# A change to a kernel

A Trainium2 kernel in raw Bass for eight cores. Each change is traced through the code before it is run; then its result is given, and at the end why.

## The inputs

From the reference program:

~~~python
D_MODEL = 1024
BATCH = 4
SEQ = 4096
DEPTH = 1
C_CONV = D_MODEL
CONV_WIDTH = 31
POOL_WINDOWS = (2, 4, 8, 16)
N_POOL_GROUPS = len(POOL_WINDOWS)
C_POOL = D_MODEL
POOL_GROUP = C_POOL // N_POOL_GROUPS
N_BRANCHES = 2
D_FF = 4 * D_MODEL
IN_COLS = 2 * C_CONV + C_POOL + N_BRANCHES * D_MODEL
RMS_EPS = 1e-6
LN_EPS = 1e-5
kernel_name = "hybrid_conv_pool_gated_block"
def setup_inputs(seed: int = 0) -> dict:
    key = jax.random.key(seed)
    ks = jax.random.split(key, 20)
    f32 = jnp.float32
    nrm = lambda k, shape, s: jax.random.normal(k, shape, f32) * s
    return {
        "x": jax.random.normal(ks[0], (BATCH, SEQ, D_MODEL), f32),
        "mix_pre_g": 1.0 + nrm(ks[1], (D_MODEL,), 0.05),
        "w_in": nrm(ks[2], (D_MODEL, IN_COLS), D_MODEL ** -0.5),
        "dw_kernel": nrm(ks[3], (CONV_WIDTH, C_CONV), CONV_WIDTH ** -0.5),
        "dw_bias": nrm(ks[4], (C_CONV,), 0.02),
        "conv_ln_g": 1.0 + nrm(ks[5], (C_CONV,), 0.05),
        "conv_ln_b": nrm(ks[6], (C_CONV,), 0.02),
        "w_conv_out": nrm(ks[7], (C_CONV, D_MODEL), C_CONV ** -0.5),
        "pool_w": nrm(ks[8], (N_POOL_GROUPS, POOL_GROUP, POOL_GROUP), POOL_GROUP ** -0.5),
        "pool_scale": 1.0 + nrm(ks[9], (C_POOL,), 0.1),
        "w_pool_out": nrm(ks[10], (C_POOL, D_MODEL), C_POOL ** -0.5),
        "w_o": nrm(ks[11], (D_MODEL, D_MODEL), D_MODEL ** -0.5),
        "mix_post_g": 1.0 + nrm(ks[12], (D_MODEL,), 0.05),
        "mlp_pre_g": 1.0 + nrm(ks[13], (D_MODEL,), 0.05),
        "w_ff1": nrm(ks[14], (D_MODEL, D_FF), D_MODEL ** -0.5),
        "w_ff2": nrm(ks[15], (D_FF, D_MODEL), D_FF ** -0.5),
        "mlp_post_g": 1.0 + nrm(ks[16], (D_MODEL,), 0.05),
    }
~~~

## The kernel

This version passes the check below.

~~~python
import numpy as np
from contextlib import ExitStack
import concourse.bass as bass
import concourse.mybir as mybir
from concourse.bass_utils import run_bass_kernel_spmd
F32 = mybir.dt.float32
BF16 = mybir.dt.bfloat16
AF = mybir.ActivationFunctionType
ALU = mybir.AluOpType
H = 32
NT = 2048
TT = H + NT
DM = 1024
NCORES = 8
RMS_EPS = 1e-6
LN_EPS = 1e-5
POOL_W = (2, 4, 8, 16)
ZW = NT + 512
OFF_U, U_N = 0, 8 * NT
OFF_Z, Z_N = OFF_U + U_N, 8 * ZW
OFF_R, R_N = OFF_Z + Z_N, 8 * NT
OFF_S, S_N = OFF_R + R_N, 3 * 8192
OFF_C, C_N = OFF_S + S_N, 13824
ARENA_N = OFF_C + C_N
class KB:
    ENG = ("pe", "act", "dve", "pool", "sp")
    N_DMA_SEM = 16
    def __init__(self, nc):
        self.nc = nc
        self.q = {e: [] for e in self.ENG}
        self.count = {e: 0 for e in self.ENG}
        self.last_write = {}
        self.readers = {}
        self.waited = {e: {} for e in self.ENG}
        self.dma_val = [0] * self.N_DMA_SEM
        self.dma_next = 0
        self.n_sw = 0
        self.ranges = {}
        self.over = {}
    def reg(self, name, *pieces):
        self.ranges[name] = pieces
        self.over[name] = []
        for n2, p2 in self.ranges.items():
            if n2 != name and any(a < c + d and c < a + b for a, b in pieces for c, d in p2):
                self.over[name].append(n2)
                self.over[n2].append(name)
    def disjoint(self, names):
        for n in names:
            self.over[n] = [m for m in self.over[n] if m not in names]
    def _need(self, eng, ev, waits):
        sk, v = ev
        if sk == "pe" and eng == "pe":
            return
        if self.waited[eng].get(sk, 0) >= v:
            return
        self.waited[eng][sk] = v
        waits[sk] = max(waits.get(sk, 0), v)
    def _clobbers(self, w):
        return [n for n in self.over.get(w, ()) if n in self.last_write or n in self.readers]
    def op(self, eng, fn, reads=(), writes=(), dma=False, after=()):
        waits = {}
        for ev in after:
            self._need(eng, ev, waits)
        writes = list(writes)
        extra = []
        for w in writes:
            extra.extend(self._clobbers(w))
        for r in reads:
            ev = self.last_write.get(r)
            if ev is not None:
                self._need(eng, ev, waits)
            if isinstance(r, tuple) and r[0] == "ps":
                for ev in self.readers.get(r, ()):
                    if ev[0] != eng:
                        self._need(eng, ev, waits)
        for w in writes + extra:
            ev = self.last_write.get(w)
            if ev is not None:
                self._need(eng, ev, waits)
            for ev in self.readers.get(w, ()):
                self._need(eng, ev, waits)
        if dma and eng == "pool":
            ev = (("w", self.n_sw), 16)
            self.n_sw += 1
        elif dma:
            slot = self.dma_next
            self.dma_next = (self.dma_next + 1) % self.N_DMA_SEM
            if self.dma_val[slot] > 0:
                self._need(eng, (("d", slot), self.dma_val[slot]), waits)
            self.dma_val[slot] += 16
            ev = (("d", slot), self.dma_val[slot])
        else:
            self.count[eng] += 1
            ev = (eng, self.count[eng])
        self.q[eng].append((waits, fn, ev, dma))
        for w in writes:
            self.last_write[w] = ev
            self.readers[w] = []
        for w in extra:
            self.last_write.pop(w, None)
            self.readers.pop(w, None)
        for r in reads:
            self.readers.setdefault(r, []).append(ev)
        return ev
    def final_wait(self, eng, resources):
        waits = {}
        for r in resources:
            ev = self.last_write.get(r)
            if ev is not None:
                self._need(eng, ev, waits)
        self.q[eng].append((waits, None, None, False))
    def emit(self, sems, block):
        deco = {"pe": block.tensor, "act": block.scalar, "dve": block.vector,
                "pool": block.gpsimd, "sp": block.sync}
        needed = {e: set() for e in self.ENG}
        for e in self.ENG:
            for waits, fn, ev, dma in self.q[e]:
                for sk, v in waits.items():
                    if sk in needed:
                        needed[sk].add(v)
        rank = {e: {v: i + 1 for i, v in enumerate(sorted(needed[e]))} for e in self.ENG}
        for e in self.ENG:
            items = self.q[e]
            def body(h, items=items):
                for waits, fn, ev, dma in items:
                    for sk, v in waits.items():
                        h.wait_ge(sems[sk], rank[sk][v] if sk in rank else v)
                    if fn is None:
                        continue
                    inst = fn(h)
                    if dma:
                        inst.then_inc(sems[ev[0]], 16)
                    elif ev[1] in rank[ev[0]]:
                        inst.then_inc(sems[ev[0]], 1)
            deco[e](body)
def build_program():
    nc = bass.Bass("TRN2", target_bir_lowering=False)
    def din(name, shape):
        return nc.dram_tensor(name, shape, F32, kind="ExternalInput").ap()
    xh = din("xh", [TT, DM])
    w_in = din("w_in", [DM, 5120])
    w_conv_out = din("w_conv_out", [DM, DM])
    pool_wt = din("pool_wt", [4, 256, 256])
    w_pool_out = din("w_pool_out", [DM, DM])
    w_o = din("w_o", [DM, DM])
    w_ff1 = din("w_ff1", [DM, 4096])
    w_ff2 = din("w_ff2", [4096, DM])
    vecs = din("vecs", [128, 24])
    gbd = din("gb", [5, DM])
    identd = din("ident", [128, 128])
    pmd = din("pm", [128, 4 * 304])
    convw = din("convw", [8, 128, 16 * 3 * 128])
    out = nc.dram_tensor("out", [NT, DM], F32, kind="ExternalOutput").ap()
    hal = nc.dram_tensor("hal", [2, H, 512], BF16, kind="Internal").ap()
    with ExitStack() as es:
        T = lambda name, shape, dt: es.enter_context(nc.sbuf_tensor(name, shape, dt))
        arena = T("arena", [128, ARENA_N], BF16)
        uth = T("uth", [128, 8, H], BF16)
        xb = T("xb", [128, 3, DM], BF16)
        gb = T("gbt", [128, 2, DM], F32)
        tmpA = T("tmpA", [128, 4, 512], F32)
        sm = T("sm", [128, 48], F32)
        bst = T("bst", [128, 16, 12], F32)
        mv = T("mv", [128, 16, 2], F32)
        rsd = T("rsd", [128, 2, 16], F32)
        epst = T("epst", [128, 2], F32)
        vec = T("vec", [128, 24], F32)
        identb = T("identb", [128, 128], BF16)
        pmb = T("pmb", [128, 4, 304], BF16)
        UH = gb[:, 0, 128:256].bitcast(BF16).rearrange("p (h m g) -> p h m g", h=2, m=2)
        junk = T("junkb", [128, DM], BF16)
        ps = es.enter_context(nc.psum_tensor("ps", [128, 8, 512], F32))
        kb = KB(nc)
        def aview(off, cnt, **dims):
            v = arena[:, off:off + cnt]
            if dims:
                names = list(dims)
                pat = "p (" + " ".join(names) + ") -> p " + " ".join(names)
                v = v.rearrange(pat, **{k: dims[k] for k in names[:-1]})
            return v
        uT = aview(OFF_U, U_N, k=8, t=NT)
        zt = aview(OFF_Z, Z_N, k=8, t=ZW)
        ru = aview(OFF_R, R_N, k=8, t=NT)
        S = [aview(OFF_S + i * 8192, 8192, k=8, n=1024) for i in range(3)]
        wp = aview(OFF_R, 8192, k=8, n=1024)
        ptm = aview(OFF_R + 8192, 8 * 1024, b=8, n=1024)
        pth = aview(OFF_C + 12288, 1024)
        xs = aview(OFF_C, 6 * 2048).bitcast(F32).rearrange("p (b n) -> p b n", b=6)
        UTt = [aview(OFF_C + b * 2304, 2304, g=16, m=144) for b in range(2)]
        Wc = [aview(OFF_C + 4608 + b * 3072, 3072, g=8, d=3, n=128) for b in range(3)]
        wgc = aview(OFF_C, 8192, k=8, n=1024)
        XT_OFF = [OFF_C + 8192, OFF_C + 10240, OFF_S + 4096, OFF_S + 6144]
        xt = [aview(o, 2048).bitcast(F32) for o in XT_OFF]
        t3v = [[aview(XT_OFF[0], 2048, r=16, m=128)], [aview(XT_OFF[1], 2048, r=16, m=128)],
               [xb[:, 0:2, :].rearrange("p b (r m) -> p (b r) m", m=128)],
               [xb[:, 2, :].rearrange("p (r m) -> p r m", m=128), aview(OFF_C + 12288, 1024, r=8, m=128)]]
        hT = aview(OFF_S, 4096, k=8, t=512)
        pwf = arena[:, OFF_Z:OFF_Z + Z_N].bitcast(F32).rearrange("p (k t) -> p k t", k=8)[:, :, 0:256]
        pws = xb[:, 0:2, :].rearrange("p b (k n) -> p (b k) n", k=4)
        def reg_cols(name, off, row, c0, n):
            kb.reg(name, *[(off + k * row + c0, n) for k in range(8)])
        for j in range(16):
            reg_cols(("ut", j), OFF_U, NT, 128 * j, 128)
        kb.reg("uT", (OFF_U, U_N))
        for b in range(4):
            for k in range(8):
                kb.reg(("z", b, k), (OFF_Z + k * ZW + 512 * (b + 1), 512))
                kb.reg(("m1", b, k), (OFF_Z + k * ZW + 512 * b, 512))
        kb.reg("pwf", *[(OFF_Z + k * ZW, 512) for k in range(8)])
        for h in range(4):
            kb.reg(("wp", h), *[(OFF_R + k * 1024 + h * 256, 256) for k in range(8)])
        for c in range(4):
            kb.reg(("pth", c), (OFF_C + 12288 + 256 * c, 256))
        for b in range(8):
            kb.reg(("ptm", b), (OFF_R + 8192 + b * 1024, 1024))
        for h in range(2):
            for r in range(16):
                kb.reg(("utm", h, r), (OFF_R + 4 * h * NT, 4 * NT))
        for cc in range(8):
            kb.reg(("um", cc), (OFF_R + cc * NT, NT))
            for q in range(4):
                kb.reg(("cv", cc, q), (OFF_R + cc * NT, NT))
            kb.reg(("s", cc), (OFF_R + cc * NT, NT))
        for h in range(2):
            kb.reg(("wglu", h), *[(OFF_S + h * 8192 + k * 1024, 512) for k in range(8)])
            kb.reg(("wglu2", h), *[(OFF_S + h * 8192 + k * 1024 + 512, 512) for k in range(8)])
        kb.reg("wgp", (OFF_S, 8192))
        kb.reg("wco", (OFF_S + 8192, 8192))
        kb.reg("wo", (OFF_S + 16384, 8192))
        for k in range(8):
            kb.reg(("w2", k), (OFF_S + 16384 + k * 1024, 1024))
        for b in range(6):
            kb.reg(("xs", b), (OFF_C + b * 2048, 2048))
        for b in range(2):
            kb.reg(("UT", b), (OFF_C + b * 2304, 2304))
            kb.reg(("UTh", b), (OFF_C + b * 2304, 2304))
            kb.disjoint([("UT", b), ("UTh", b)])
        for b in range(3):
            kb.reg(("Wc", b), (OFF_C + 4608 + b * 3072, 3072))
        kb.reg("wgc", (OFF_C, 8192))
        for b in range(4):
            kb.reg(("xt", b), (XT_OFF[b], 2048))
            kb.reg(("hT", b), (OFF_S, 4096))
        kb.disjoint([("hT", b) for b in range(4)])
        kb.reg(("t3", 0, 0), (XT_OFF[0], 2048))
        kb.reg(("t3", 1, 0), (XT_OFF[1], 2048))
        kb.reg(("t3", 3, 1), (OFF_C + 12288, 1024))
        kb.reg(("t3", 2, 0), (ARENA_N, 2048))
        kb.reg(("t3", 3, 0), (ARENA_N + 2048, 1024))
        for b in range(3):
            kb.reg(("xb", b), (ARENA_N + b * 1024, 1024))
        kb.reg(("gb", 0), (ARENA_N + 4096, 2048))
        for h in range(2):
            kb.reg(("UH", h), (ARENA_N + 4096 + 256 + 128 * h, 128))
        for h in range(2):
            for mh in range(2):
                kb.reg(("uhx", h, mh), (ARENA_N + 4096 + 128 * h, 128))
            kb.disjoint([("uhx", h, 0), ("uhx", h, 1)])
        for h in range(2):
            kb.reg(("xth", h), (XT_OFF[1] + h * 1024, 1024))
        kb.disjoint([("utm", h, r) for h in range(2) for r in range(16)])
        kb.disjoint([("cv", cc, q) for cc in range(8) for q in range(4)])
        def ff1_base(c):
            return (OFF_U if c % 2 == 0 else OFF_R) + (c // 2) * 512
        def ff1_view(c):
            return (uT if c % 2 == 0 else ru)[:, :, (c // 2) * 512:(c // 2) * 512 + 512]
        for c in range(8):
            reg_cols(("ff1", c), ff1_base(c), NT, 0, 512)
        FF2_SLOT = {(0, 0): ("z", 4), (0, 1): ("z", 0), (0, 2): ("z", 1), (0, 3): ("z", 2),
                    (1, 0): ("z", 3), (1, 1): ("s", 8192), (1, 2): ("s", 12288), (1, 3): ("s", 20480)}
        def ff2_view(hh, i):
            kind, v = FF2_SLOT[(hh, i)]
            if kind == "z":
                return zt[:, :, v * 512:(v + 1) * 512]
            return aview(OFF_S + v, 4096, f=8, n=512)
        for (hh, i), (kind, v) in FF2_SLOT.items():
            if kind == "z":
                reg_cols(("ff2", hh, i), OFF_Z, ZW, v * 512, 512)
            else:
                kb.reg(("ff2", hh, i), (OFF_S + v, 4096))
        def h1_off(f):
            if f < 16:
                return OFF_C + f * 512
            if f < 24:
                return OFF_S + 4096 + (f - 16) * 512
            return OFF_S + 16384 + (f - 24) * 512
        for f in range(32):
            kb.reg(("h1", f), (h1_off(f), 512))
        def h1v(f):
            return aview(h1_off(f), 512)
        st = {"bank": 0, "k": 0, "alt": 0, "xi": 0, "ti": 0}
        def nb():
            b = st["bank"]
            st["bank"] = (b + 1) % 8
            return b
        def PSK(b):
            return ("ps", b)
        def alt():
            st["alt"] ^= 1
            return "act" if st["alt"] else "dve"
        def nti(n=4):
            st["ti"] = (st["ti"] + 1) % n
            return st["ti"]
        def MM(out_ap, lhsT, rhs, start, stop, reads, writes, skip=False):
            kb.op("pe", lambda e: e.matmul(out_ap, lhsT=lhsT, rhs=rhs, start=start, stop=stop, skip_group_check=skip), reads=reads, writes=writes)
        def TR(out_ap, in_ap, ident_ap, reads, writes):
            kb.op("pe", lambda e: e.transpose(out_ap, in_ap, ident_ap), reads=reads, writes=writes)
        def ACT(out_ap, in_ap, func, reads, writes, bias=None, scale=None, accum=None):
            kw = {}
            if bias is not None:
                kw["bias"] = bias
            if scale is not None:
                kw["scale"] = scale
            if accum is not None:
                kw["accum_out"] = accum
            kb.op("act", lambda e: e.activation(out=out_ap, in_=in_ap, func=func, **kw), reads=reads, writes=writes)
        def TTOP(eng, out_ap, in0, in1, op, reads, writes):
            kb.op(eng, lambda e: e.tensor_tensor(out=out_ap, in0=in0, in1=in1, op=op), reads=reads, writes=writes)
        def TS(eng, out_ap, in0, s1, op0, reads, writes, s2=None, op1=None):
            kw = {} if op1 is None else {"op1": op1}
            kb.op(eng, lambda e: e.tensor_scalar(out=out_ap, in0=in0, scalar1=s1, scalar2=s2, op0=op0, **kw), reads=reads, writes=writes)
        def STT(out_ap, in0, scalar, in1, op0, op1, reads, writes):
            kb.op("dve", lambda e: e.scalar_tensor_tensor(out=out_ap, in0=in0, scalar=scalar, in1=in1, op0=op0, op1=op1),
                  reads=reads, writes=writes)
        def RECIP(out_ap, in_ap, reads, writes):
            kb.op("dve", lambda e: e.reciprocal(out_ap, in_ap), reads=reads, writes=writes)
        def COPY(eng, out_ap, in_ap, reads, writes):
            if eng == "act":
                ACT(out_ap, in_ap, AF.Copy, reads, writes)
            else:
                kb.op(eng, lambda e: e.tensor_copy(out_ap, in_ap), reads=reads, writes=writes)
        def DMA(eng, out_ap, in_ap, reads, writes, after=()):
            return kb.op(eng, lambda e: e.dma_start(out=out_ap, in_=in_ap), reads=reads, writes=writes, dma=True, after=after)
        def DTR(out_ap, in_ap, reads, writes):
            return kb.op("sp", lambda e: e.dma_start(out=out_ap, in_=in_ap, transpose=True), reads=reads, writes=writes, dma=True)
        def wload(sl_ap, src_ap, keys, after=()):
            return DMA("pool", sl_ap, src_ap, [], keys, after=after)
        w_in_v = w_in.rearrange("(k p) n -> p k n", p=128)
        wco_v = w_conv_out.rearrange("(k p) n -> p k n", p=128)
        wpo_v = w_pool_out.rearrange("(k p) n -> p k n", p=128)
        wo_v = w_o.rearrange("(k p) n -> p k n", p=128)
        wff1_v = w_ff1.rearrange("(k p) n -> p k n", p=128)
        wff2_v = w_ff2.rearrange("(f p) n -> p f n", p=128)
        xmain = xh[H:TT, :].rearrange("(j p) n -> j p n", p=128)
        omain = out.rearrange("(j p) n -> j p n", p=128)
        def vcol(base, cc):
            return vec[:, base + cc:base + cc + 1]
        def next_k():
            k = st["k"]
            st["k"] = (k + 1) % 16
            return k
        def rstd_col(P, k):
            ACT(sm[:P, 16 + k:17 + k], sm[:P, k:k + 1], AF.Sqrt, [("sm", k), "eps0"], [("sm", 16 + k)],
                bias=epst[:P, 0:1], scale=1.0 / DM)
            RECIP(sm[:P, 32 + k:33 + k], sm[:P, 16 + k:17 + k], [("sm", 16 + k)], [("sm", 32 + k)])
            return sm[:P, 32 + k:33 + k], ("sm", 32 + k)
        def norm_part(P, src_ap, src_key, gslot):
            k = next_k()
            bi = st["xi"]
            st["xi"] = (bi + 1) % 3
            ACT(junk[:P, :], src_ap, AF.Square, [src_key], ["junkb", ("sm", k)], accum=sm[:P, k:k + 1])
            rs, rsk = rstd_col(P, k)
            STT(xb[:P, bi, :], src_ap, rs, gb[:P, gslot, :], ALU.mult, ALU.mult, [src_key, rsk, ("gb", gslot)], [("xb", bi)])
            return bi
        def transp_part(P, bi, evict):
            b = nb()
            psb = ps[:, b, :].bitcast(BF16)
            for kc in range(8):
                TR(psb[:, kc * 128:kc * 128 + P], xb[:P, bi, kc * 128:(kc + 1) * 128], identb[:P, :P],
                   [("xb", bi), "identb"], [PSK(b)])
            evict(b, psb)
        ORDER = [0, 1, 2, 3, 4, 5, -1] + list(range(6, 16))
        def x_stage(j, after=()):
            b = ORDER.index(j) % 6
            if j < 0:
                return DMA("sp", xs[:H, b, :], xh[0:H, :], [], [("xs", b)], after=after)
            return DMA("sp", xs[:, b, :], xmain[j], [], [("xs", b)], after=after)
        def a_norm(j):
            P = H if j < 0 else 128
            n = ORDER.index(j)
            bis[j] = norm_part(P, xs[:P, n % 6, :], ("xs", n % 6), 0)
            if n + 6 < len(ORDER):
                x_stage(ORDER[n + 6], [wp_ev[3]] if n == 0 else [])
        def a_transp(j, bi):
            if j < 0:
                transp_part(H, bi, lambda b, psb: COPY(
                    "dve", uth[:], psb.rearrange("p (k t) -> p k t", k=8)[:, :, 0:H], [PSK(b)], ["uth"]))
            else:
                transp_part(128, bi, lambda b, psb: COPY(
                    "dve", uT[:, :, 128 * j:128 * j + 128], psb.rearrange("p (k t) -> p k t", k=8), [PSK(b)], [("ut", j)]))
        pbank = {}
        def a_proj(j, c):
            hh = c // 2
            if c % 2 == 0:
                pbank[(j, hh)] = nb()
            b = pbank[(j, hh)]
            for kc in range(8):
                MM(ps[:, b, (c % 2) * 256:(c % 2) * 256 + 256], uT[:, kc, 128 * j:128 * j + 128], wp[:, kc, c * 256:(c + 1) * 256],
                   kc == 0, kc == 7, [("ut", j), ("wp", c)], [PSK(b)])
            if c % 2:
                COPY("act", ptm[:, j % 8, hh * 512:(hh + 1) * 512], ps[:, b, :], [PSK(b)], [("ptm", j % 8)])
        def a_proj_halo():
            b = nb()
            for kc in range(8):
                for c in range(4):
                    MM(ps[32 * c:32 * c + H, b, 0:256], uth[:, kc, :], wp[:, kc, c * 256:(c + 1) * 256], kc == 0, kc == 7,
                       ["uth", ("wp", c)], [PSK(b)], True)
            for c in range(4):
                COPY(alt(), pth[:H, c * 256:(c + 1) * 256], ps[32 * c:32 * c + H, b, 0:256], [PSK(b)], [("pth", c)])
        def a_projh(j, hh):
            b = nb()
            for kc in range(8):
                MM(ps[:, b, :], uT[:, kc, 128 * j:128 * j + 128], wp[:, kc, hh * 512:(hh + 1) * 512], kc == 0, kc == 7,
                   [("ut", j), ("wp", 2 * hh), ("wp", 2 * hh + 1)], [PSK(b)])
            COPY("act", ptm[:, j % 8, hh * 512:(hh + 1) * 512], ps[:, b, :], [PSK(b)], [("ptm", j % 8)])
        def a_pool(t4, cc):
            bz = nb()
            g = cc // 2
            cs = slice(cc * 128, (cc + 1) * 128)
            if t4 == 0:
                MM(ps[:, bz, 0:16], pth[:H, cs], pmb[:H, g, 288:304], True, False, [("pth", g), "pmb"], [PSK(bz)], True)
            else:
                MM(ps[:, bz, 0:16], ptm[:, (4 * t4 - 1) % 8, cs], pmb[:, g, 272:288], True, False, [("ptm", (4 * t4 - 1) % 8), "pmb"], [PSK(bz)], True)
            for i in range(4):
                j = 4 * t4 + i
                a0 = 0 if j == 0 else 144
                n = 128 if i == 3 else 144
                MM(ps[:, bz, i * 128:i * 128 + n], ptm[:, j % 8, cs], pmb[:, g, a0:a0 + n], False, i == 3, [("ptm", j % 8), "pmb"], [PSK(bz)], True)
            COPY(("dve", "act")[cc % 2], zt[:, cc, 512 + 512 * t4:1024 + 512 * t4], ps[:, bz, :], [PSK(bz)], [("z", t4, cc)])
        DMA("act", gb[0:1, 1, :], gbd[0:1, :], [], [("gb", 1)])
        DMA("sp", tmpA[:, 1, 0:128], identd, [], [("tmpA", 1)])
        x_ev = {0: x_stage(0), 1: x_stage(1)}
        wp_ev = [wload(wp[:, :, c * 256:(c + 1) * 256], w_in_v[:, :, 2048 + c * 256:2048 + (c + 1) * 256], [("wp", c)]) for c in range(4)]
        for j, before in ((2, 0), (3, 1), (4, 2), (5, 3)):
            x_ev[j] = x_stage(j, [x_ev[before]])
        DMA("sp", vec[:], vecs, [], ["vec"])
        kb.op("dve", lambda e: e.memset(tmpA[0:1, 0, 0:128], 1.0), writes=[("tmpA", 0)])
        kb.op("dve", lambda e: e.memset(epst[:, 0:1], RMS_EPS), writes=["eps0"])
        kb.op("dve", lambda e: e.memset(epst[:, 1:2], LN_EPS), writes=["eps1"])
        ACT(sm[:, 31:32], epst[:, 0:1], AF.Sqrt, ["eps0"], [("sm", 31)])
        COPY("dve", identb[:], tmpA[:, 1, 0:128], [("tmpA", 1)], ["identb"])
        for hh in range(2):
            MM(ps[:, hh, :], tmpA[0:1, 0, 0:128], gb[0:1, 1, hh * 512:(hh + 1) * 512], True, True, [("tmpA", 0), ("gb", 1)], [PSK(hh)])
            COPY("dve", gb[:, 0, hh * 512:(hh + 1) * 512], ps[:, hh, :], [PSK(hh)], [("gb", 0)])
        st["bank"] = 2
        wload(pmb[:].rearrange("p g n -> p (g n)"), pmd, ["pmb"])
        def glu_load(h):
            wload(S[h][:, :, 0:512], w_in_v[:, :, h * 512:(h + 1) * 512], [("wglu", h)])
            wload(S[h][:, :, 512:1024], w_in_v[:, :, 1024 + h * 512:1024 + (h + 1) * 512], [("wglu2", h)])
        glu_load(0)
        wload(S[2], wpo_v, [("w2", k) for k in range(8)])
        glu_load(1)
        bis = {}
        def a_t(j):
            a_transp(j, bis[j])
        a_norm(0)
        a_t(0)
        a_norm(1)
        a_proj(0, 0)
        a_t(1)
        a_norm(2)
        a_proj(1, 0)
        a_t(2)
        a_norm(3)
        for j in range(2):
            a_proj(j, 1)
        a_projh(2, 0)
        a_t(3)
        a_norm(4)
        a_projh(3, 0)
        for j in range(4):
            a_proj(j, 2)
        a_t(4)
        a_norm(5)
        for j in range(4):
            a_proj(j, 3)
        a_projh(4, 0)
        a_projh(4, 1)
        a_t(5)
        a_norm(-1)
        a_norm(6)
        a_projh(5, 0)
        a_projh(5, 1)
        a_t(-1)
        a_t(6)
        a_norm(7)
        a_proj_halo()
        a_projh(6, 0)
        a_projh(6, 1)
        a_t(7)
        a_norm(8)
        pools = [(t4, cc) for t4 in range(4) for cc in range(8)]
        def some_pools(n):
            for _ in range(n):
                a_pool(*pools.pop(0))
        some_pools(8)
        for j in range(7, 16):
            if j + 2 < 16:
                a_norm(j + 2)
            if j + 1 < 16:
                a_t(j + 1)
            some_pools({8: 2, 9: 2, 10: 2, 11: 2, 12: 2, 13: 2, 14: 2, 15: 2}.get(j, 0))
            a_projh(j, 0)
            a_projh(j, 1)
            if j == 8:
                DMA("sp", pwf, pool_wt.rearrange("g (k p) n -> p (g k) n", p=128), [], ["pwf"])
        ru_cg = ru.rearrange("p c (g x) -> p (c g) x", g=16)
        u_all = [("ut", j) for j in range(16)]
        def glu(h, r):
            ba, bg = nb(), nb()
            for po, col, wk in ((ba, 0, "wglu"), (bg, 512, "wglu2")):
                for kc in range(8):
                    MM(ps[:, po, :], uT[:, kc, :].rearrange("p (m r) -> p r m", r=16)[:, r, :], S[h][:, kc, col:col + 512], kc == 0, kc == 7,
                       (u_all if kc == 0 and r == 0 else []) + ["uT", (wk, h)], [PSK(po)])
            t_i = nti()
            ACT(tmpA[:, t_i, :], ps[:, bg, :], AF.Sigmoid, [PSK(bg)], [("tmpA", t_i)])
            TTOP("dve", ru_cg[:, 64 * h:64 * h + 64, r * 8:r * 8 + 8], ps[:, ba, :].rearrange("p (g c) -> p g c", c=8),
                 tmpA[:, t_i, :].rearrange("p (g c) -> p g c", c=8), ALU.mult, [PSK(ba), ("tmpA", t_i)], [("utm", h, r)])
        uhs = [junk[:64, h * 256:(h + 1) * 256] for h in range(2)]
        uhx = [gb[:, 0, 64 * h:64 * h + 64].bitcast(BF16) for h in range(2)]
        def glu_halo(h):
            b = nb()
            for kc in range(8):
                for i in range(4):
                    MM(ps[32 * i:32 * i + H, b, 0:256], uth[:, kc, :], S[h][:, kc, 256 * i:256 * i + 256], kc == 0, kc == 7,
                       ["uth", ("wglu" if i < 2 else "wglu2", h)], [PSK(b)], True)
            t_i = nti()
            ACT(tmpA[:64, t_i, 0:256], ps[64:128, b, 0:256], AF.Sigmoid, [PSK(b)], [("tmpA", t_i)])
            TTOP("dve", uhs[h], ps[:64, b, 0:256], tmpA[:64, t_i, 0:256], ALU.mult, [PSK(b), ("tmpA", t_i)], [("uhs", h)] + (["junkb"] if h == 0 else []))
            for q in range(2):
                DMA("sp", hal[h][:, 256 * q:256 * q + 256], uhs[h][32 * q:32 * q + 32, :], [("uhs", h)], [("hal", h, q)])
            for mh in range(2):
                DMA("sp", uhx[h][mh * 64:(mh + 1) * 64, :].rearrange("g (r c) -> g r c", r=16),
                    hal[h][mh * 16:(mh + 1) * 16, :].rearrange("r (g c) -> g r c", c=8), [("hal", h, 0), ("hal", h, 1)], [("uhx", h, mh)])
        def halo_t(h):
            b = nb()
            psb = ps[:, b, :].bitcast(BF16)
            TR(psb[:, 0:128], uhx[h][:], identb[:], [("uhx", h, 0), ("uhx", h, 1), "identb"], [PSK(b)])
            COPY("dve", UH[:, h, :, :].rearrange("p m g -> p (m g)"), psb[:, 0:128], [PSK(b)], [("UH", h)])
        def fold_scale():
            for q in range(8):
                TS("dve", pws[:, q, :], pwf[:, q, :], vcol(16, q), ALU.mult, ["pwf", "vec"], [("xb", q // 4)])
        def fold(g):
            for i in range(2):
                for hh in range(2):
                    b = nb()
                    for dk in range(2):
                        MM(ps[:, b, :], pws[:, 2 * g + dk, i * 128:(i + 1) * 128], S[2][:, 2 * g + dk, hh * 512:(hh + 1) * 512],
                           dk == 0, dk == 1, [("xb", g // 2), ("w2", 2 * g + dk)], [PSK(b)])
                    fold_ev.append((b, 2 * g + i, hh))
            while fold_ev:
                b, row, hh = fold_ev.pop(0)
                COPY(alt(), S[2][:, row, hh * 512:(hh + 1) * 512], ps[:, b, :], [PSK(b)], [("w2", row)])
        fold_ev = []
        def wc_load(w):
            wload(Wc[w % 3].rearrange("p g d n -> p (g d n)"), convw[w // 2][:, (w % 2) * 3072:(w % 2 + 1) * 3072], [("Wc", w % 3)])
        def cv_t2(cc):
            bf, h = cc % 2, cc // 4
            DTR(UTt[bf][:, :, 16:144], ru[:, cc, :], [("utm", h, r) for r in range(16)] + [("um", cc)], [("UT", bf)])
            COPY("dve", UTt[bf][:, :, 14:16], UH[:, h, :, 16 * (cc % 4):16 * (cc % 4) + 16].rearrange("p m g -> p g m"),
                 [("UH", h)], [("UTh", bf)])
        def cv_mm(cc, q):
            bf = cc % 2
            w = cc * 2 + q // 2
            b = nb()
            for g4 in range(4):
                gl = q * 4 + g4
                for d in range(3):
                    MM(ps[:, b, g4 * 128:(g4 + 1) * 128], UTt[bf][:, gl, 14 + d:142 + d], Wc[w % 3][:, gl % 8, d, :], d == 0, d == 2,
                       [("UT", bf), ("UTh", bf), ("Wc", w % 3)], [PSK(b)])
            dst = ru[:, cc, :].rearrange("p (r g c) -> p g r c", r=16, g=16)[:, q * 4:q * 4 + 4, :, :]
            bia = gb[:, 1, cc * 128 + q * 32:cc * 128 + q * 32 + 32].rearrange("p (g o c) -> p g o c", g=4, o=1).to_broadcast([128, 4, 16, 8])
            TTOP("dve", dst, ps[:, b, :].rearrange("p (g r c) -> p g r c", g=4, r=16), bia, ALU.add,
                 [PSK(b), ("gb", 1)], [("cv", cc, q)])
            if q % 2 == 1 and w + 3 < 16:
                wc_load(w + 3)
        def ln_stat(h, r):
            kb.op("dve", lambda e: e.bn_stats(out=bst[:, r, 6 * h:6 * h + 6], in_=ru[:, 4 * h:4 * h + 4, r * 128:(r + 1) * 128]),
                  reads=[("cv", cc, q) for cc in range(4 * h, 4 * h + 4) for q in range(4)], writes=[("bst", h, r)])
        def ln_aggr(r):
            kb.op("dve", lambda e: e.bn_aggr(out=mv[:, r, :], in_=bst[:, r, :]), reads=[("bst", 0, r), ("bst", 1, r)], writes=[("mv", r)])
        def ln_rstd():
            ACT(rsd[:, 0, :], mv[:, :, 1:2].rearrange("p r o -> p (r o)"), AF.Sqrt, [("mv", r) for r in range(16)] + ["eps1"], ["sd"],
                bias=epst[:, 1:2], scale=1.0)
            RECIP(rsd[:, 1, :], rsd[:, 0, :], ["sd"], ["rsd"])
        def ln_apply(r):
            v = ru[:, :, r * 128:(r + 1) * 128]
            TS("dve", v, v, mv[:, r, 0:1], ALU.subtract, [("mv", r), "rsd"] + [("cv", cc, q) for cc in range(8) for q in range(4)],
               [("nr", r)], s2=rsd[:, 1, r:r + 1], op1=ALU.mult)
        def cv_t3(cc):
            i = cc % 4
            for h in range(2 if i == 3 else 1):
                n = 8 if i == 3 else 16
                DTR(t3v[i][h], ru[:, cc, h * n * 128:(h + 1) * n * 128], [("nr", r) for r in range(16)], [("t3", i, h)])
        def cv_silu(cc):
            i = cc % 4
            sv = ru[:, cc, :].rearrange("p (m r) -> p m r", r=16)
            for h, t in enumerate(t3v[i]):
                n = 16 // len(t3v[i])
                ACT(sv[:, :, h * n:(h + 1) * n], t.rearrange("p r m -> p m r"), AF.Silu,
                    [("t3", i, k) for k in range(len(t3v[i]))] + ["vec"], [("s", cc)], bias=vcol(8, cc), scale=vcol(0, cc))
        def gate_pool(blk, cc):
            by, bg = nb(), nb()
            for kc in range(8):
                MM(ps[:, by, :], S[2][:, kc, cc * 128:(cc + 1) * 128], zt[:, kc, 512 + blk * 512:1024 + blk * 512], kc == 0, kc == 7,
                   [("z", blk, kc), ("w2", kc)], [PSK(by)])
            for kc in range(8):
                MM(ps[:, bg, :], S[0][:, kc, cc * 128:(cc + 1) * 128], uT[:, kc, blk * 512:(blk + 1) * 512], kc == 0, kc == 7,
                   ["uT", "wgp"], [PSK(bg)])
            t_i = nti()
            ACT(tmpA[:, t_i, :], ps[:, bg, :], AF.Sigmoid, [PSK(bg)], [("tmpA", t_i)])
            TTOP("dve", zt[:, cc, blk * 512:(blk + 1) * 512], ps[:, by, :], tmpA[:, t_i, :], ALU.mult,
                 [PSK(by), ("tmpA", t_i)], [("m1", blk, cc)])
        def gate_conv_g(blk, cc):
            bg = nb()
            for kc in range(8):
                MM(ps[:, bg, :], wgc[:, kc, cc * 128:(cc + 1) * 128], uT[:, kc, blk * 512:(blk + 1) * 512], kc == 0, kc == 7,
                   ["uT", "wgc"], [PSK(bg)])
            t_i = nti(4 if blk == 0 else 2)
            ACT(tmpA[:, t_i, :], ps[:, bg, :], AF.Sigmoid, [PSK(bg)], [("tmpA", t_i)])
            return t_i
        def gate_conv_y(blk, cc, t_i):
            by = nb()
            for kc in range(8):
                MM(ps[:, by, :], S[1][:, kc, cc * 128:(cc + 1) * 128], ru[:, kc, blk * 512:(blk + 1) * 512], kc == 0, kc == 7,
                   [("s", kc), "wco"], [PSK(by)])
            m1 = zt[:, cc, blk * 512:(blk + 1) * 512]
            TTOP("dve", tmpA[:, t_i, :], ps[:, by, :], tmpA[:, t_i, :], ALU.mult, [PSK(by), ("tmpA", t_i)], [("tmpA", t_i)])
            TTOP("dve", m1, tmpA[:, t_i, :], m1, ALU.add, [("tmpA", t_i), ("m1", blk, cc)], [("m1", blk, cc)])
        gate_ahead = []
        def gate_conv(blk, cc):
            if blk == 0:
                if cc == 0:
                    gate_ahead.extend(gate_conv_g(0, c) for c in range(3))
                elif cc < 6:
                    gate_ahead.append(gate_conv_g(0, cc + 2))
                gate_conv_y(0, cc, gate_ahead.pop(0))
            else:
                gate_conv_y(blk, cc, gate_conv_g(blk, cc))
        DMA("sp", gb[:, 1, :], gbd[4:5, :].partition_broadcast(128), [], [("gb", 1)])
        for w in range(3):
            wc_load(w)
        for r in range(16):
            glu(0, r)
            if r in (0, 1):
                some_pools(4)
            if r == 2:
                glu_halo(0)
            if r == 6:
                fold_scale()
            if r in (9, 11, 13, 15):
                fold((r - 9) // 2)
        wload(S[0][:, :, :], w_in_v[:, :, 4096:5120], ["wgp"])
        def interleave(main, side, lead=0):
            n, m = len(main), len(side)
            done = 0
            for i, f in enumerate(main):
                f()
                want = 0 if i < lead else (i - lead + 1) * m // (n - lead)
                while done < want:
                    side[done]()
                    done += 1
        def conv_pieces(ccs):
            ccs = list(ccs)
            out_p = [lambda c=ccs[0]: cv_t2(c)]
            for i, c in enumerate(ccs):
                if i + 1 < len(ccs):
                    out_p.append(lambda c=ccs[i + 1]: cv_t2(c))
                for q in range(4):
                    out_p.append(lambda c=c, q=q: cv_mm(c, q))
            return out_p
        halo_t(0)
        main = [lambda r=r: glu(1, r) for r in range(16)]
        main.insert(1, lambda: glu_halo(1))
        side0 = conv_pieces(range(4))
        side0.pop(0)()
        side0.pop(0)()
        interleave(main, side0, 3)
        halo_t(1)
        groups = [lambda b=b, c=c: gate_pool(b, c) for b in range(4) for c in range(8)]
        side1 = conv_pieces(range(4, 8))
        for n, r in enumerate(range(16)):
            side1.insert(2 * n + 3, lambda r=r: ln_stat(0, r))
        side1.pop(0)()
        side1.pop(0)()
        interleave(groups[:12], side1, 3)
        wload(S[1][:, :, :], wco_v, ["wco"], after=[kb.last_write[("Wc", 0)]])
        wload(wgc, w_in_v[:, :, 3072:4096], ["wgc"])
        def ln_a(rs):
            for r in rs:
                ln_stat(1, r)
                ln_aggr(r)
        def ln_b(rs):
            for r in rs:
                ln_apply(r)
        side2 = [lambda q=q: ln_a(range(4 * q, 4 * q + 4)) for q in range(4)] + [ln_rstd] + \
                [lambda q=q: ln_b(range(4 * q, 4 * q + 4)) for q in range(4)]
        interleave(groups[12:20], side2)
        def t3_pair(i):
            cv_t3(2 * i)
            cv_t3(2 * i + 1)
        def silu_pair(i):
            cv_silu(2 * i)
            cv_silu(2 * i + 1)
        DMA("sp", gb[:, 1, :], gbd[1:2, :].partition_broadcast(128), [], [("gb", 1)])
        DMA("sp", gb[:, 0, :], gbd[2:3, :].partition_broadcast(128), [], [("gb", 0)])
        t3_pair(0)
        t3_pair(1)
        for n in range(20, 32):
            groups[n]()
            if n in (23, 26, 29, 31):
                i = (n - 22) // 3
                silu_pair(i)
                if i < 2:
                    t3_pair(i + 2)
        wload(S[2][:, :, :], wo_v, ["wo"])
        def ff1_load(c):
            wload(ff1_view(c), wff1_v[:, :, c * 512:(c + 1) * 512], [("ff1", c)])
        def ff2_load(hh, i):
            wload(ff2_view(hh, i), wff2_v[:, 8 * i:8 * i + 8, hh * 512:(hh + 1) * 512], [("ff2", hh, i)])
        ff2_load(0, 0)
        def resid_a(b2, tb):
            k, k2 = next_k(), next_k()
            tt = tmpA[:, 2 * tb:2 * tb + 2, :].rearrange("p a n -> p (a n)")
            kk = [("tmpA", 2 * tb), ("tmpA", 2 * tb + 1)]
            def tt_half(hh):
                TTOP("dve", tt[:, hh * 512:(hh + 1) * 512], ps[:, b2[hh], :], gb[:, 1, hh * 512:(hh + 1) * 512], ALU.mult,
                     [PSK(b2[hh]), ("gb", 1)], [("tmpA", 2 * tb + hh)])
            tt_half(0)
            ACT(junk[:, 0:512], ps[:, b2[0], :], AF.Square, [PSK(b2[0])], ["junkb", ("sm", k)], accum=sm[:, k:k + 1])
            ACT(junk[:, 512:1024], ps[:, b2[1], :], AF.Square, [PSK(b2[1])], ["junkb", ("sm", k2)], accum=sm[:, k2:k2 + 1])
            TTOP("dve", sm[:, k:k + 1], sm[:, k:k + 1], sm[:, k2:k2 + 1], ALU.add, [("sm", k), ("sm", k2)], [("sm", k)])
            tt_half(1)
            ACT(sm[:, 16 + k:17 + k], sm[:, k:k + 1], AF.Sqrt, [("sm", k), "eps0"], [("sm", 16 + k)],
                bias=epst[:, 0:1], scale=1.0 / DM)
            return (k, tt, kk)
        def resid_b(ctx, res_ap, res_key, j):
            k, tt, kk = ctx
            RECIP(sm[:, 32 + k:33 + k], sm[:, 16 + k:17 + k], [("sm", 16 + k)], [("sm", 32 + k)])
            STT(res_ap, tt, sm[:, 32 + k:33 + k], res_ap, ALU.mult, ALU.add, kk + [("sm", 32 + k), res_key], [res_key])
            DMA("sp", omain[j], res_ap, [res_key], [("outh", j)])
        def e_load(j):
            DMA("sp", xt[j % 4], xmain[j], [], [("xt", j % 4)])
        def h_transp(j, bi):
            tl = j % 4
            DTR(hT[:, :, tl * 128:(tl + 1) * 128], xb[:, bi, :], [("xb", bi)], [("hT", tl)])
        e_pend = []
        def e_norm(j):
            e_pend.append((j, norm_part(128, xt[j % 4], ("xt", j % 4), 0)))
        def e_tile(j):
            if 1 <= j <= 4:
                e_norm(j - 1)
            if j + 2 < 16:
                e_load(j + 2)
            b2 = (nb(), nb())
            for hh in range(2):
                for kc in range(8):
                    MM(ps[:, b2[hh], :], zt[:, kc, j * 128:(j + 1) * 128], S[2][:, kc, hh * 512:(hh + 1) * 512], kc == 0, kc == 7,
                       [("m1", j // 4, kc), "wo"], [PSK(b2[hh])])
            if e_pend and e_pend[0][0] <= j - 2:
                h_transp(*e_pend.pop(0))
            ctx = resid_a(b2, 1)
            resid_b(ctx, xt[j % 4], ("xt", j % 4), j)
        e_load(0)
        e_load(1)
        FF2_ORDER = [(0, 1), (0, 2), (0, 3), (1, 0)]
        for blk in range(4):
            main = [lambda c=c: gate_conv(blk, c) for c in range(8)]
            side = [lambda i=i: e_tile(4 * (blk - 1) + i) for i in range(4)] if blk else []
            interleave(main, side)
            if blk:
                ff2_load(*FF2_ORDER[blk - 1])
            ff1_load(2 * blk)
            ff1_load(2 * blk + 1)
        ff2_load(1, 1)
        ff2_load(1, 2)
        def s6_load(j):
            DMA("sp", xt[0], omain[j], [("outh", j)], [("xt", 0)])
        def s6_norm():
            return norm_part(128, xt[0], ("xt", 0), 0)
        def ff1_unit(fc):
            b = nb()
            c, fl = fc // 4, fc % 4
            wv = ff1_view(c)
            for kc in range(8):
                MM(ps[:, b, :], wv[:, kc, fl * 128:(fl + 1) * 128], hT[:, kc, :], kc == 0, kc == 7,
                   [("ff1", c)] + [("hT", t) for t in range(4)], [PSK(b)])
            t_i = nti(2)
            ACT(tmpA[:, t_i, :], ps[:, b, :], AF.Relu, [PSK(b)], [("tmpA", t_i)])
            TTOP("dve", h1v(fc), tmpA[:, t_i, :], tmpA[:, t_i, :], ALU.mult, [("tmpA", t_i)], [("h1", fc)])
        def last_tile(b2):
            parts = [(0, 512, b2[0], 0), (512, 256, b2[1], 0), (768, 256, nb(), 0)]
            tt = tmpA[:, 2:4, :].rearrange("p a n -> p (a n)")
            ks = []
            for c0, n, b, o in parts:
                hh, w0 = c0 // 512, c0 % 512
                for fc in range(32):
                    MM(ps[:, b, 0:n], h1v(fc)[:, 384:512], ff2_view(hh, fc // 8)[:, fc % 8, w0:w0 + n],
                       fc == 0, fc == 31, [("h1", fc), ("ff2", hh, fc // 8)], [PSK(b)])
                k = next_k()
                ks.append(k)
                ACT(junk[:, c0:c0 + n], ps[:, b, 0:n], AF.Square, [PSK(b)], ["junkb", ("sm", k)], accum=sm[:, k:k + 1])
                if len(ks) > 1:
                    TTOP("dve", sm[:, k:k + 1], sm[:, ks[-2]:ks[-2] + 1], sm[:, k:k + 1], ALU.add, [("sm", k), ("sm", ks[-2])], [("sm", k)])
                TTOP("dve", tt[:, c0:c0 + n], ps[:, b, 0:n], gb[:, 1, c0:c0 + n], ALU.mult, [PSK(b), ("gb", 1)], [("tmpA", 2 + hh)])
            k = ks[-1]
            ACT(sm[:, 16 + k:17 + k], sm[:, k:k + 1], AF.Sqrt, [("sm", k), "eps0"], [("sm", 16 + k)], bias=epst[:, 0:1], scale=1.0 / DM)
            RECIP(sm[:, 32 + k:33 + k], sm[:, 16 + k:17 + k], [("sm", 16 + k)], [("sm", 32 + k)])
            for h, eng in enumerate(("sp", "act")):
                c = slice(h * 512, (h + 1) * 512)
                STT(xt[1][:, c], tt[:, c], sm[:, 32 + k:33 + k], xt[1][:, c], ALU.mult, ALU.add,
                    [("tmpA", 2 + h), ("sm", 32 + k), ("xth", h)], [("xth", h)])
                DMA(eng, omain[15][:, c], xt[1][:, c], [("xth", h)], [("outl", h)])
        for blk in range(4):
            main = [lambda f=f: ff1_unit(f) for f in range(32)]
            if blk == 0:
                interleave(main[:12], [lambda i=i: e_tile(12 + i) for i in range(4)])
                ff2_load(1, 0)
                ff2_load(1, 3)
                DMA("sp", gb[:, 1, :], gbd[3:4, :].partition_broadcast(128), [], [("gb", 1)])
                main = main[12:]
            for f in main[:-6]:
                f()
            if blk < 3:
                s6_load(4 * blk + 4)
                bi = s6_norm()
            for f in main[-6:]:
                f()
            for tl in range(4):
                j = 4 * blk + tl
                last = j == 15
                DMA("sp", xt[1], omain[j], [("outh", j)], [("xth", 0), ("xth", 1)] if last else [("xt", 1)])
                b2 = (nb(), nb())
                if last:
                    last_tile(b2)
                    continue
                for hh in range(2):
                    x = 2 * tl + hh
                    if blk < 3 and x < 4:
                        if x < 3:
                            s6_load(4 * blk + 5 + x)
                        h_transp(4 * blk + 4 + x, bi)
                        if x < 3:
                            bi = s6_norm()
                    for fc in range(32):
                        MM(ps[:, b2[hh], :], h1v(fc)[:, tl * 128:(tl + 1) * 128], ff2_view(hh, fc // 8)[:, fc % 8, :],
                           fc == 0, fc == 31, [("h1", fc), ("ff2", hh, fc // 8)], [PSK(b2[hh])])
                if not last:
                    ctx = resid_a(b2, 1)
                    resid_b(ctx, xt[1], ("xt", 1), j)
        kb.final_wait("sp", [("outh", j) for j in range(16)] + [("outl", h) for h in range(2)])
        sems = {}
        for e in ("pe", "act", "dve", "pool"):
            sems[e] = es.enter_context(nc.semaphore("s_" + e))
        for i in range(KB.N_DMA_SEM):
            sems[("d", i)] = es.enter_context(nc.semaphore("s_d%d" % i))
        for i in range(kb.n_sw):
            sems[("w", i)] = es.enter_context(nc.semaphore("s_w%d" % i))
        block = es.enter_context(nc.Block())
        kb.emit(sems, block)
    return nc
def _pool_mats(first):
    pm = np.zeros((128, 4, 304), np.float32)
    t = np.arange(128)
    for g, w in enumerate(POOL_W):
        d = t[None, :] - t[:, None]
        band = ((d >= 0) & (d < w)).astype(np.float32)
        std = band / w - np.eye(128, dtype=np.float32)
        cnt = np.minimum(t + 1, w).astype(np.float32)
        fst = band / cnt[None, :] - np.eye(128, dtype=np.float32)
        tp = np.arange(128)[:, None]
        tt = np.arange(16)[None, :]
        prev = ((tt + 128 - tp) < w).astype(np.float32) / w
        pm[:, g, 0:128] = (fst if first else std)
        pm[:, g, 128:144] = prev
        pm[:, g, 144:272] = std
        pm[:, g, 272:288] = prev
        pm[0:32, g, 288:304] = prev[96:128, :]
    return pm.reshape(128, 4 * 304)
def _conv_mats(dw_kernel):
    k = np.asarray(dw_kernel, np.float32)
    W = np.zeros((8, 16, 8, 16, 3, 16, 8), np.float32)
    kk = k.reshape(31, 8, 16, 8)
    for d in range(3):
        for r in range(16):
            for rp in range(16):
                j = 16 * (d - 2) + r - rp + 30
                if 0 <= j <= 30:
                    for c in range(8):
                        W[:, r, c, :, d, rp, c] = kk[j, :, :, c]
    return W.reshape(8, 128, 16 * 3 * 128)
def _prep_inputs(inp):
    f = lambda a: np.ascontiguousarray(np.asarray(a, dtype=np.float32))
    x = f(inp["x"])
    cm = lambda v: f(v).reshape(8, 128).T
    vecs = np.zeros((128, 24), np.float32)
    vecs[:, 0:8] = cm(inp["conv_ln_g"])
    vecs[:, 8:16] = cm(inp["conv_ln_b"])
    vecs[:, 16:24] = cm(inp["pool_scale"])
    gbm = np.stack([f(inp["mix_pre_g"]), f(inp["mix_post_g"]), f(inp["mlp_pre_g"]), f(inp["mlp_post_g"]), f(inp["dw_bias"])])
    shared = {k: f(inp[k]) for k in ("w_in", "w_conv_out", "w_pool_out", "w_o", "w_ff1", "w_ff2")}
    shared["pool_wt"] = f(np.transpose(f(inp["pool_w"]), (0, 2, 1)))
    shared["vecs"] = vecs
    shared["gb"] = gbm
    shared["ident"] = np.eye(128, dtype=np.float32)
    shared["convw"] = _conv_mats(inp["dw_kernel"])
    maps = []
    for c in range(NCORES):
        b, half = divmod(c, 2)
        xh = np.zeros((TT, DM), np.float32)
        if half == 1:
            xh[:, :] = x[b, NT - H:2 * NT, :]
        else:
            xh[H:, :] = x[b, 0:NT, :]
        m = dict(shared)
        m["xh"] = xh
        m["pm"] = _pool_mats(first=(half == 0))
        maps.append(m)
    return maps
def kernel(**inputs):
    maps = _prep_inputs(inputs)
    nc = build_program()
    res = run_bass_kernel_spmd(nc, maps, core_ids=list(range(NCORES)))
    outs = [np.asarray(r["out"], dtype=np.float32) for r in res.results]
    y = np.stack(outs).reshape(4, 2 * NT, DM)
    return y
~~~

## The check

Each version is built for the chip and then run in the instruction-level simulator with its race detector on. The run must end, and the outputs must be finite and agree with the reference within bounds. A version can fail by a data race, a semaphore race, a deadlock, NaN or inf, wrong values, a read of memory that it has not written, or a refusal by the build. The simulator fills memory that was never written with NaN and refuses most reads of bytes that still belong to an earlier tile.

## Change 1, to the kernel above

~~~diff
--- before.py
+++ after.py
@@ -553,10 +553,11 @@
                 COPY(alt(), S[2][:, row, hh * 512:(hh + 1) * 512], ps[:, b, :], [PSK(b)], [("w2", row)])
         fold_ev = []
         def wc_load(w):
-            wload(Wc[w % 3].rearrange("p g d n -> p (g d n)"), convw[w // 2][:, (w % 2) * 3072:(w % 2 + 1) * 3072], [("Wc", w % 3)])
+            kb.op("pool", lambda e: e.dma_start(out=Wc[w % 3].rearrange("p g d n -> p (g d n)"), in_=convw[w // 2][:, (w % 2) * 3072:(w % 2 + 1) * 3072],
+                                                max_dma_last_dim=1024), writes=[("Wc", w % 3)], dma=True)
         def cv_t2(cc):
             bf, h = cc % 2, cc // 4
-            DTR(UTt[bf][:, :, 16:144], ru[:, cc, :], [("utm", h, r) for r in range(16)] + [("um", cc)], [("UT", bf)])
+            DTR(UTt[bf][:, :, 16:144], ru[:, cc, :], ([("utm", h, r) for r in range(16)] if cc % 4 == 0 else []) + [("um", cc)], [("UT", bf)])
             COPY("dve", UTt[bf][:, :, 14:16], UH[:, h, :, 16 * (cc % 4):16 * (cc % 4) + 16].rearrange("p m g -> p g m"),
                  [("UH", h)], [("UTh", bf)])
         def cv_mm(cc, q):
@@ -594,10 +595,10 @@
                 DTR(t3v[i][h], ru[:, cc, h * n * 128:(h + 1) * n * 128], [("nr", r) for r in range(16)], [("t3", i, h)])
         def cv_silu(cc):
             i = cc % 4
-            sv = ru[:, cc, :].rearrange("p (m r) -> p m r", r=16)
             for h, t in enumerate(t3v[i]):
                 n = 16 // len(t3v[i])
-                ACT(sv[:, :, h * n:(h + 1) * n], t.rearrange("p r m -> p m r"), AF.Silu,
+                ACT(ru[:, cc, :].rearrange("p (q r m) -> p q r m", q=4, r=16)[:, :, h * n:(h + 1) * n, :],
+                    t.rearrange("p r (q m) -> p q r m", q=4), AF.Silu,
                     [("t3", i, k) for k in range(len(t3v[i]))] + ["vec"], [("s", cc)], bias=vcol(8, cc), scale=vcol(0, cc))
         def gate_pool(blk, cc):
             by, bg = nb(), nb()
@@ -625,7 +626,8 @@
                 MM(ps[:, by, :], S[1][:, kc, cc * 128:(cc + 1) * 128], ru[:, kc, blk * 512:(blk + 1) * 512], kc == 0, kc == 7,
                    [("s", kc), "wco"], [PSK(by)])
             m1 = zt[:, cc, blk * 512:(blk + 1) * 512]
-            TTOP("dve", tmpA[:, t_i, :], ps[:, by, :], tmpA[:, t_i, :], ALU.mult, [PSK(by), ("tmpA", t_i)], [("tmpA", t_i)])
+            tv = tmpA[:, t_i, :].rearrange("p (m r) -> p r m", r=16)
+            TTOP("dve", tv, ps[:, by, :].rearrange("p (r m) -> p r m", r=16), tv, ALU.mult, [PSK(by), ("tmpA", t_i)], [("tmpA", t_i)])
             TTOP("dve", m1, tmpA[:, t_i, :], m1, ALU.add, [("tmpA", t_i), ("m1", blk, cc)], [("m1", blk, cc)])
         gate_ahead = []
         def gate_conv(blk, cc):
@@ -650,7 +652,6 @@
                 fold_scale()
             if r in (9, 11, 13, 15):
                 fold((r - 9) // 2)
-        wload(S[0][:, :, :], w_in_v[:, :, 4096:5120], ["wgp"])
         def interleave(main, side, lead=0):
             n, m = len(main), len(side)
             done = 0
@@ -675,6 +676,7 @@
         side0 = conv_pieces(range(4))
         side0.pop(0)()
         side0.pop(0)()
+        wload(S[0][:, :, :], w_in_v[:, :, 4096:5120], ["wgp"], after=[kb.last_write[("UT", 1)]])
         interleave(main, side0, 3)
         halo_t(1)
         groups = [lambda b=b, c=c: gate_pool(b, c) for b in range(4) for c in range(8)]
~~~

### Trace

1. The diff, hunk by hunk.
   - `wc_load`: the pool DMA is now built through `kb.op` with `max_dma_last_dim=1024`. It touches `Wc[w % 3]`, `convw` and key `("Wc", w % 3)`.
   - `cv_t2`: the 16 `("utm", h, r)` reads are kept only for `cc % 4 == 0`, and `("um", cc)` stays. It touches `ru[:, cc, :]` and `UTt[bf]`.
   - `cv_silu`: the output order in `ru[:, cc, :]` becomes (q r m), with the input viewed as `p q r m`.
   - `gate_conv_y`: the first multiply views PSUM as (r m) and `tmpA` as (m r).
   - `wgp` load: moved after `halo_t(0)` and two `cv_t2` calls, with `after=[kb.last_write[("UT", 1)]]`.

2. `wc_load`. The destination row is 8·3·128 = 3072 bf16 and the source row is 3072 fp32. For w=0, `convw[0][:, 0:3072]`; for w=1, `3072:6144`; for w=15, `convw[7][:, 3072:6144]`. A last dim limited to 1024 gives 3 runs per partition, 384 in all. Could the lambda see a later `w`? `w` is the parameter of each call, so no. Could tracking be lost? `dma=True` on pool still gives its own `("w", n)` semaphore with value 16, and `writes` is unchanged. The transfer casts fp32 to bf16; the Trainium skill's page on DMA allows a cast only from GpSimd, and this one stays there. The printed lines do not show the builder's signature for `max_dma_last_dim`, so the keyword remains a small unknown.

3. `cv_t2`, read after write. Who orders `ru[:, 1, :]` before its transpose when `("utm", 0, r)` is no longer named? The sequence is `cv_t2(0)`, `cv_t2(1)`, then `cv_mm(0, 0..3)`, `cv_t2(2)`, and so on. `cv_t2(0)` waits on sp for the DVE event of `("utm", 0, 15)`, the largest of the 16. Each glu multiply writes `ru_cg[:, 64*h:64*h + 64, ...]`, which is four cc rows, so that one wait covers rows 0 to 3. DTRs for cc=1, 2, 3 sit behind it on the same sp queue, so they cannot be issued before the wait is met. For the second half, `side1` begins with `cv_t2(4)`, and 4 % 4 = 0, so it waits for the `("utm", 1, r)` writes; 5, 6 and 7 follow. The order holds.

4. `cv_t2`, write after read. Does `cv_mm(1, q)` still wait for DTR(1) to finish reading `ru[:, 1, :]`? Its key `("cv", 1, q)` covers (OFF_R + 2048, 2048). `_clobbers` finds `("um", 1)` because it has a reader. Could that reader have been dropped earlier? `("cv", 0, q)` overlaps `("utm", 0, r)` and `("um", 0)`, but not `("um", 1)`. `glu(1, r)` writes OFF_R + 8192 onward and overlaps only um 4 to 7, whose DTRs come after all glu(1) writes. The reader survives, and DVE waits at q=0. The case cc=7 runs the same way with `("um", 7)`. What the smaller read list removes is only waits on transposes of other rows.

5. UT buffers. `("UT", bf)` still carries the PE readers of `cv_mm(cc-2)`, so DTR(2) into buffer 0 waits for `cv_mm(0, 3)`. The DVE copy fills columns 14:16 and the DTR fills 16:144, so the bytes stay disjoint.

6. `cv_silu` layout. After LN, `ru` holds position r·128 + m for time 16m + r. The transpose buffers `t` are [r, m=128] per channel. Input (q, r, m') reads m = 32q + m', which is time 512q + 16m' + r. The output lands at 512q + 32r + m'. First: q=0, r=0, m'=0 goes to 0. Middle: q=2, r=5, m'=7, time 1024+112+5 = 1141, goes to 1024+160+7 = 1191. Last: q=3, r=15, m'=31, time 2047, goes to 2047. Every position is covered once, and each 512 block keeps its own times. For i=3, h=0 takes r 0:8 and h=1 takes r 8:16; each `t` has 1024 elements = 8·128, so the shapes [128,4,8,32] agree. For i=2, xb 0:2 gives 16·128 and shape [128,4,16,32] agrees.

7. Is the operand legal? There are three free dims on each side with inner step 1; the Trainium skill's SBUF page gives an operand a 4-D layout with the partition taken from dim 0. `cv_mm` already has three free dims in its DVE operands. The output is bf16 in SBUF, so the PSUM narrow-write rule does not apply.

8. Could silu overwrite bytes a transpose still reads? Each ACT reads `("t3", i, k)` for every k of that i, so both halves of DTR for cc=3 or 7 have landed before the first half writes. The new scattered half-writes of h=0 touch bytes the h=1 DTR read, but that DTR is in the awaited list. This closes.

9. `gate_conv_y`. Matmul column p = 32r + m' of block blk now holds time 16m' + r. `ps[...].rearrange("p (r m) -> p r m", r=16)` reads [16, 32] at 32r + m. `tmpA` viewed `(m r) -> p r m` addresses 16m + r. For r=5, m=7, PSUM column 167 meets `tmpA` element 117, whose sigmoid came from natural-order `uT` column 117. The result is written in place through the identical view, and the later add to `m1` is in natural order. Only one input is from PSUM, and the output is fp32 SBUF. Does anything else read `("s", kc)` in the old order? The only reader is this matmul; LN works before silu. `e_tile` reads `zt`, which is natural.

10. `ff1_load` over `ru`. `ff1_load(2*blk+1)` overwrites columns blk·512 to +512 of each row after `gate_conv(blk, ...)`. Since q is the outer dim of the new layout, blocks blk+1 to 3 remain whole, and the matmul readers on `("s", kc)` guard the overwritten one. A layout with r outermost over 2048 would have been destroyed here; this one is not.

11. Moved `wgp` load. Does `("UT", 1)` exist in `last_write`? The two pops run `cv_t2(0)` and `cv_t2(1)`; the second writes it, and `("UTh", 1)` is declared disjoint, so it is not popped. The `wgp` write still clobbers `("wglu", 0)` and `("wglu2", 0)`, whose PE readers include `glu(0, 15)` and `glu_halo(0)`. `gate_pool` is issued later and reads `"wgp"`.

12. Could this wait make a cycle? Pool waits for DTR(1); sp waits for glu(0) on DVE and earlier halo DMAs; those need PE and weights loaded earlier on pool. `wc_load(3)` follows `wgp` on pool and is needed only by `cv_mm(1, 2)`. `Wc` 0 to 2 are issued before. No edge returns. The sp slot semaphore is reused only after a wait for its previous value, so wait ≥ v has one meaning.

13. Weighing. No ordering gap or value error was found. The riskiest new access is the permuted silu output, closed by `tv` and the (r m) PSUM view using the same 16 by 32 split, with blocks outermost. The remaining doubt is builder acceptance of `max_dma_last_dim` and of the three-free-dim ACT operand. The forecast is a pass.

Verdict before the run: it passes the check (chance of passing: 90 in 100).

### Result

The version passed the check. It also gave the right result on a Trainium2 chip.

## Why change 1 passed

A near version failed with a data race:

~~~text
RaceCondition: Single-core race (core 0)
WRITE(arena) without proper synchronization with prior op READ(arena) which is PE instruction #2277, but this WRITE is only synchronized with PE instructions through #2268. The current op is SDMA packets on SWDGE queue 0 (qPoolDynamic) engines 0,1,2,3,4,5,6,7,8,9,10,11,12,13,14,15 (#32 on engine 0).
Prior Instruction I-2649 :  PE Matmult out=[dt.float32@ps_set+512:[[4096, 128], [1, 512]]] in=[dt.bfloat16@arena_set+36896:[[91648, 128], [128, 16], [1, 32]], dt.bfloat16@arena_set+61440:[[91648, 128], [1, 128]]] start_tensor_calc=True stop_tensor_calc=False tile_size=(128, 128) tile_position=(0, 0) 
[cut]
~~~

From that version to this one:

~~~diff
--- before.py
+++ after.py
@@ -597,6 +597,7 @@
             i = cc % 4
             for h, t in enumerate(t3v[i]):
-                n = 2048 // len(t3v[i])
-                ACT(ru[:, cc, h * n:(h + 1) * n], t.rearrange("p r m -> p (r m)"), AF.Silu,
+                n = 16 // len(t3v[i])
+                ACT(ru[:, cc, :].rearrange("p (q r m) -> p q r m", q=4, r=16)[:, :, h * n:(h + 1) * n, :],
+                    t.rearrange("p r (q m) -> p q r m", q=4), AF.Silu,
                     [("t3", i, k) for k in range(len(t3v[i]))] + ["vec"], [("s", cc)], bias=vcol(8, cc), scale=vcol(0, cc))
         def gate_pool(blk, cc):
@@ -623,5 +624,5 @@
             by = nb()
             for kc in range(8):
-                MM(ps[:, by, :], S[1][:, kc, cc * 128:(cc + 1) * 128], ru[:, kc, :].rearrange("p (r m) -> p r m", r=16)[:, :, 32 * blk:32 * blk + 32], kc == 0, kc == 7,
+                MM(ps[:, by, :], S[1][:, kc, cc * 128:(cc + 1) * 128], ru[:, kc, blk * 512:(blk + 1) * 512], kc == 0, kc == 7,
                    [("s", kc), "wco"], [PSK(by)])
             m1 = zt[:, cc, blk * 512:(blk + 1) * 512]
~~~

The silu output is stored as (q, r, m'), so position 512q + 32r + m' stays inside its own block of 512 columns. That matters because, after each block's `gate_conv` calls, `ff1_load(2 * blk + 1)` overwrites columns 512·blk to 512·blk + 511 of every `ru` row. At that point `op` knows only the `("s", kc)` readers recorded so far. It waits for those, then pops the key, so a later reader finds no `last_write` to wait on.

In the near version r was outermost over 2048, and the matmul read `[:, :, 32 * blk:32 * blk + 32]`: 16 runs of 32 across the row. The message's read starts at 36896, which is OFF_R 36864 + 32, with steps `[128, 16], [1, 32]`. Its stationary operand is at 61440, the start of `S[1]`. That is block 1, kc=0, cc=0. Block 0's last gate matmul fits PE #2268. Eight `gate_conv_g` matmuls follow, and #2277 is the first of `gate_conv_y(1, 0)`. The write is likely `ff1_load(1)`, whose columns 0 to 511 include four of the 16 runs; its address is not printed.

Here block 1 reads `ru[:, kc, blk * 512:(blk + 1) * 512]`, columns 512 to 1023, which that load leaves alone. Time order is restored by `tv` and the (r m) PSUM view. The overlap rule comes from the code, and the missing order from the message. The version's chip run also gave the right result.

The trace in hindsight. The forecast was right. Step 10 decided it: it tied the outermost q to `ff1_load` and said that r outermost over 2048 would be destroyed, which is the near version's layout. Step 9 closed the value side; its 167 and 117 recount correctly.

Two steps have a false statement. Step 6 says "After LN, `ru` holds position r·128 + m for time 16m + r". By `cv_mm`'s `dst`, the position is r·128 + 8g + c, where 8g + c is the channel within cc, and m is the partition. Its later mapping of `t`, with 1141 to 1191, is right. Step 12 says that `wc_load(3)` is needed only by `cv_mm(1, 2)`. By `w = cc * 2 + q // 2`, `cv_mm(1, 3)` reads it too; the absence of a cycle does not depend on this.

Step 2's doubt about `max_dma_last_dim`, a guess on the unprinted builder signature, and step 13's doubt about the ACT operand with three free dims are settled by the pass and the chip run.

To carry over. When a change permutes an activation buffer that later weight loads overwrite piece by piece, check that each block's reads stay inside the piece not yet overwritten, because this tracker waits only for readers recorded before the load.
